# A change to a kernel

A Trainium2 kernel in raw Bass. Each change is traced through the code before it is run; then its result is given, and at the end why.

## The inputs

From the reference program:

~~~python
D_MODEL = 1024
BATCH = 1
SEQ = 256
DEPTH = 2
HEAD_DIM = 64
N_HEADS = D_MODEL // HEAD_DIM
SB_HEADS = N_HEADS // 4
DIL_HEADS = N_HEADS - SB_HEADS
DIL_PATTERNS = ((128, 1), (512, 4), (2048, 16))
DIL_GROUP_HEADS = DIL_HEADS // len(DIL_PATTERNS)
OUT_WIDTH = (SB_HEADS + DIL_GROUP_HEADS) * HEAD_DIM
BLOCK = 128
N_BUCKETS = 32
MAX_DISTANCE = 2048
D_FF = 2816
RWKV_HEAD = 64
RWKV_HEADS = D_MODEL // RWKV_HEAD
D_DECAY_LORA = 64
D_AAA_LORA = 64
D_GATE_LORA = 160
NORM_EPS = 1e-6
GN_EPS = 64e-5
NEG_INF = -1e30
N_EVEN = (DEPTH + 1) // 2
N_ODD = DEPTH // 2
GRID_W = 64
CTX_LEN = 256
Q_BLOCK = 128
ROPE_THETA = 10000.0
EPS = 1e-6
N_MOD = 6
N_BRANCH = 3
CONV_DIM = 512
CONV_WIDTH = 31
MLA_HEADS = 8
MLA_Q_RANK = 384
MLA_KV_RANK = 256
MLA_NOPE = 64
MLA_ROPE = 32
MLA_V = 64
MLA_QK = MLA_NOPE + MLA_ROPE
GQA_HEADS = 8
GQA_KV_HEADS = 2
GQA_HEAD_DIM = 64
GQA_GROUP = GQA_HEADS // GQA_KV_HEADS
FFN_CONV_WIDTH = 3
MLA_SCALE = MLA_QK ** -0.5
def setup_inputs(seed=0):
    out = dict(first_inputs(seed))
    for name, value in second_inputs(seed + 1).items():
        if name != "x":
            out[name + "_2"] = value
    return out
def setup_inputs(seed=0):
    import zlib
    import numpy as np
    out = dict(_drawn_inputs(seed))
    spreads = {}
    factors = {'attn_q_norm': 7.578,
     'attn_k_norm': 7.41,
     'rw_w1': 8.0,
     'rw_w2': 8.0,
     'rw_a1': 3.104,
     'rw_a2': 3.08,
     'rw_kk': 5.546,
     'rw_lnx_g': 2.925,
     'rw_lnx_b': 8.0,
     'ctx_2': 4.494,
     'b_mod_2': 5.698,
     'g_norm1_2': 8.0,
     'g_norm2_2': 3.517,
     'b_gate_2': 8.0,
     'conv_dw_b_2': 8.0,
     'conv_ln_g_2': 8.0,
     'conv_ln_b_2': 8.0,
     'g_q_a_2': 8.0,
     'w_q_b_2': 3.815,
     'g_kv_a_2': 8.0,
     'g_mla_q_2': 8.0,
     'g_mla_k_2': 8.0,
     'g_gqa_q_2': 8.0,
     'g_gqa_k_2': 8.0,
     'ffn_dw_b_2': 8.0}
    for name, (base, spread) in spreads.items():
        noise = np.random.default_rng([zlib.crc32(name.encode()), seed]).standard_normal(out[name].shape)
        drawn = base * np.exp(spread * noise) if base else spread * noise
        out[name] = __import__('jax').numpy.asarray(drawn.astype(out[name].dtype))
    for name, factor in factors.items():
        out[name] = (out[name] * factor).astype(out[name].dtype)
    return out
~~~

## The kernel

This version passes the check below. Parts that the changes do not touch are left out, as marked.

~~~python
from contextlib import ExitStack
import concourse.bass as bass
import concourse.mybir as mybir
import numpy as np
F32 = mybir.dt.float32
F32R = mybir.dt.float32r
BF16 = mybir.dt.bfloat16
ALU = mybir.AluOpType
ACT = mybir.ActivationFunctionType
AX_X = mybir.AxisListType.X
P = 128
D = 1024
KT = D // P
S = 256
NT = S // P
HD = 64
# ... lines 17 to 23 left out
RW_HEADS = 16
# ... lines 25 to 27 left out
MH, NOPE, ROPE, QK = 8, 64, 32, 96
GH, GKV = 8, 2
# ... lines 30 to 37 left out
RING = 3
# ... lines 39 to 147 left out
    def take(self, blocks=1):
# ... lines 149 to 160 left out
def build(nc, d, out, ffn_tiles, stream_tiles):
    tiles = d["weights"].shape[0]
    ctx = ExitStack()
    with ctx:
# ... lines 165 to 192 left out
        ps = ctx.enter_context(nc.psum_tensor("ps", [P, 8, 512], F32))
# ... lines 194 to 196 left out
        def C(name, n=P):
            return const[:, CCOL[name]:CCOL[name] + n]
# ... lines 199 to 206 left out
        sq = carve(0, KT, S)
# ... lines 208 to 300 left out
        sq_g = carve(5240, 5, S)
# ... lines 302 to 314 left out
        HEADS = MH + GH
# ... lines 316 to 363 left out
        def _(pool):
# ... lines 365 to 398 left out
            for c in range(NT):
# ... lines 400 to 428 left out
        def _(pe):
            w = Weights(pe, ring, loaded, s["freed"])
            mm_n = [0]
            def warm(bank, count, cols=S):
                for _ in range(count):
                    pe.matmul(ps[:, bank, 0:cols], C("ones"), const[:, 0:cols], start=True, stop=True)
            def norm(n):
                for k in range(KT):
                    if k % 2 == 0:
                        pe.wait_ge(s["sq_ready"], QUARTERS * n + k // 2 + 1)
                    mm = pe.matmul(ps[:, 4, 0:S], C("ones"), norm_sq[:, k, :], start=(k == 0), stop=(k == KT - 1))
                mm.then_inc(s["ss_ready"], 1)
            def pairs(count, kt, rhs, h_need=None):
                for p in range(count):
                    if mm_n[0] >= 4:
                        pe.wait_ge(s["mm_evac"], mm_n[0] - 3)
                    for m in range(2):
                        for k in range(kt):
                            if h_need is not None and p == m == 0 and k % 2 == 0:
# ... lines 448 to 460 left out
            def ffn(n, h_need):
                base, t0, u0 = n * FPAIRS, ffn_tiles[n], n * FTILES
                assert w.n == t0 * BLOCKS
                warm(3, 1)
# ... lines 465 to 470 left out
                def product(t, b, into, high, low, start, stop):
                    wh, wl = [w_parts[:, (t0 + t) % 2, part, b * P:(b + 1) * P] for part in range(2)]
                    first = pe.matmul(into, wh, high, start=start, stop=False, skip_group_check=True)
                    pe.matmul(into, wh, low, start=False, stop=False, skip_group_check=True)
                    return first, pe.matmul(into, wl, high, start=False, stop=stop, skip_group_check=True)
                def project(t, i, bank):
                    for m in range(2):
                        arrived(t, i, m)
                        for k in range(KT):
                            first, mm = product(t, m * KT + k, ps[:, bank, m * S:(m + 1) * S], h_parts[:, 0, k, :], h_parts[:, 1, k, :],
                                                k == 0, k == KT - 1)
                            if m == k == 0:
                                first.then_inc(s["freed"], 1)
                    return mm
                def first_gate():
                    for m in range(2):
                        pe.wait_ge(s["w_high"], 2 * u0 + m + 1)
                        into = ps[:, 0, m * S:(m + 1) * S]
                        part = lambda which, k: w_parts[:, t0 % 2, which, (m * KT + k) * P:(m * KT + k + 1) * P]
                        for k in range(KT):
                            if m == 0 and k % 2 == 0:
                                warm(3, 1 if k else 5 if n >= 4 else 4)
                                pe.wait_ge(s["h_high"], QUARTERS * n + k // 2 + 1)
                            mm = pe.matmul(into, part(0, k), h_parts[:, 0, k, :], start=(k == 0), stop=False, skip_group_check=True)
# ... lines 495 to 497 left out
                        for k in range(KT):
                            pe.matmul(into, part(1, k), h_parts[:, 0, k, :], start=False, stop=False, skip_group_check=True)
                        for k in range(KT):
                            if m == 0 and k % 2 == 0:
                                pe.wait_ge(s["h_low"], QUARTERS * n + k // 2 + 1)
                            mm = pe.matmul(into, part(0, k), h_parts[:, 1, k, :], start=False, stop=(k == KT - 1), skip_group_check=True)
                    return mm
                def down(t, i, buf, j, last=False):
                    pe.wait_ge(s["act_ready"], base + j + 1)
                    for r in range(2):
                        arrived(t, i, r)
                        cols = slice(r * S, (r + 1) * S)
                        for m in range(KT):
                            first, mm = product(t, r * KT + m, ps[:, 4 + m // 2, (m % 2) * S:(m % 2 + 1) * S],
                                                act_parts[:, buf, 0, cols], act_parts[:, buf, 1, cols], False, last and r == 1)
                            if r == m == 0:
                                first.then_inc(s["freed"], 1)
# ... lines 515 to 532 left out
            def split_block():
# ... lines 534 to 540 left out
                high, low = [half_parts[:, (halves[0] - 1) % 3, part, b:b + P] for part in range(2)]
# ... lines 542 to 553 left out
            def split_row():
                high, _, opens = split_block()
                for _ in range(3):
                    split_block()
# ... lines 558 to 570 stand in the diff
                for _ in range(count):
                    split_one((0, 1))
            def split_opening(i):
                for m in range(2):
# ... lines 575 to 577 left out
                    blocks = [split_block() for _ in range(KT)]
                    for k, (high, low, opens) in enumerate(blocks):
                        if m == 0 and k % 2 == 0:
                            warm((mm_n[0] + 2) % 4, 1 if k else 8)
# ... lines 582 to 584 left out
                    for k, (high, low, opens) in enumerate(blocks):
# ... lines 586 to 588 left out
                    for k, (high, low, opens) in enumerate(blocks):
# ... lines 590 to 594 left out
            def attention():
                split_opening(0)
                split_one((0, 1))
                distance_bias()
                split_one((0, 1))
# ... lines 600 to 608 left out
                split_one((0, 1))
                split_one((0, 1))
                split_one((0, 1))
# ... lines 612 to 626 left out
                split_one((0, 1))
                spread_norms(0)
                split_one((0, 1))
# ... lines 630 to 632 left out
                for i in range(SB_HEADS):
                    pe.matmul(ps[:, 4 + i, 0:S], tri, z_sp[:, i, 0:S], start=True, stop=False, skip_group_check=True)
                    pe.matmul(ps[:, 4 + i, P:S], C("ones"), z_sp[:, i, S:SBW], start=False, stop=True, skip_group_check=True)
                    mm = pe.matmul(ps[:, 4 + i, S:SBW], tri, z_sp[:, i, S:SBW], start=True, stop=True)
                mm.then_inc(s["sb_cum"], 1)
                def value(g, steps):
                    for k in steps:
                        high, low, opens = split_row()
                        for t in range(NT):
# ... lines 642 to 645 left out
                def order_biases(b):
                    if b >= 2:
                        pe.wait_ge(s["flip_used"], b - 1)
                    pe.matmul(ps[:, 2 + b % 2, :], C("flip"), flipped[:, 2 * b:2 * b + 2, :].rearrange("p n w -> p (n w)"),
# ... lines 650 to 661 left out
                def scores(js):
# ... lines 663 to 665 left out
                    for g in range(3):
                        for part in range(2):
                            for j in js:
                                at, r, hh = 1 + 3 * ((j + 1) % 2) + g, rows_of(j), GROUP * g + j
                                q, k = qk[r, 4 + hh // 2, :], qk[r, 10 + hh // 2, :]
                                if part == 0:
# ... lines 672 to 676 left out
                def turn(j):
                    pe.wait_ge(s["dl_p"], j + 1)
                    for g in range(3):
                        for c in range(3):
                            cols = slice(c * P, (c + 1) * P)
                            mm = pe.transpose(ps[:, 1 + 3 * ((j + 1) % 2) + g, cols], logit[:, j % 2, g, cols], C("ident"))
                    mm.then_inc(s["dl_t"], 1)
                def weigh(js):
                    for j in js:
                        pe.wait_ge(s["dl_pt"], j + 1)
                    for g in range(3):
                        for tt in range(NT):
                            for j in js:
                                o, c = ps[rows_of(j), 7, (j // 2) * S:(j // 2 + 1) * S], S + (GROUP * g + j) * HD
                                mm = pe.matmul(o[:, tt * P:S], val[:, tt, c:c + HD], probT[:, j % 2, g, tt * S:(S, SBW)[tt]], start=(g == tt == 0),
                                               stop=(g == 2 and tt == 1), skip_group_check=True)
                                if g == 2 and tt == 1:
                                    mm.then_inc(s["dl_o"], 1)
# ... lines 695 to 708 left out
                weigh((0, 1))
                pe.wait_ge(s["sb_w"], 1)
                for two in ((0, 1), (2, 3)):
                    for tt in range(NT):
# ... lines 713 to 719 left out
                weigh((2, 3))
                warm(1, 3)
                pe.wait_ge(s["merged_low"], 1)
                for p in range(4):
                    for m in range(2):
                        into = ps[:, p, m * S:(m + 1) * S]
                        blocks = [split_block() for _ in range(4)]
                        if p or m:
                            for k, (high, low, opens) in enumerate(blocks):
# ... lines 729 to 731 left out
                        for k, (high, low, opens) in enumerate(blocks):
# ... lines 733 to 736 left out
                        for k, (high, low, opens) in enumerate(blocks):
# ... lines 738 to 740 left out
                        for k, (high, low, opens) in enumerate(blocks):
# ... lines 742 to 745 left out
            def rwkv():
# ... lines 747 to 750 left out
                column = lambda m, half=0: slice(m * P + half * HD, m * P + P if half is None else m * P + (half + 1) * HD)
# ... lines 752 to 832 left out
                for i, src in enumerate((rw_k, rw_b)):
                    for m in range(KT):
                        mm = pe.transpose(ps[:, 4 + 2 * i + m // 4, (m % 4) * P:(m % 4 + 1) * P], src[:, m, 0:P], C("ident"))
# ... lines 836 to 842 left out
                for t in range(NT):
                    for m in range(KT):
                        mm = pe.transpose(ps[:, 2 * t + m // 4, (m % 4) * P:(m % 4 + 1) * P], rw_vT[:, m, t * P:(t + 1) * P], C("ident"))
# ... lines 846 to 959 left out
                for p in range(4):
                    pe.wait_ge(*((s["rw_ys"], 3) if p < 2 else (s["rw_ys2"], 1)))
                    pe.matmul(ps[:, 4 + p, :], C("head_ones"), y[:, 2 * p:2 * p + 2, :].rearrange("p m t -> p (m t)"), start=True, stop=True)\
# ... lines 963 to 1002 left out
            def stream(t):
                i, full, slot = t["i"], t["full"], t["slot"]
                flat = lambda v: v.rearrange("p a b -> p (a b)")
                split_opening(i + 1)
                if full:
                    split_one((0, 1))
                    split_one((0, 1))
                    split_pairs(2)
                else:
                    split_one((1,))
                split_one((0,))
                pe.wait_ge(s["mm_evac"], mm_n[0] - 3)
                wv = [split_block() for _ in range(KT)]
                for tt in range(NT):
# ... lines 1017 to 1020 left out
                mm_n[0] += 1
                if full:
                    split_pairs(2)
                halves_of = lambda v, tt: v[..., tt * P:(tt + 1) * P]
# ... lines 1025 to 1044 stand in the diff
                    pe.wait_ge(s["mm_evac"], mm_n[0] - 3)
                    for m in range(2):
                        for k in range(2):
                            mm = pe.matmul(ps[:, mm_n[0] % 4, m * S:(m + 1) * S], w.take(), kva[:, k, :], start=(k == 0), stop=(k == 1))
# ... lines 1049 to 1052 left out
                for k in range(2):
                    wv = w.take(4)
                    for tt in range(NT):
# ... lines 1056 to 1058 left out
                            mm.then_inc(s["mm_ready"], 1)
                mm_n[0] += 2
                gates_at = lambda: split_pairs(2)
                ones_q = C("ones")[0:QK, 0:QK]
# ... lines 1063 to 1073 stand in the diff
                pe.wait_ge(s["mk_sq"], i + 1)
                for b in range(4):
                    mm = pe.matmul(ps[0:QK, 4 + b, :], ones_q, flat(sq[0:QK, 2 * b:2 * b + 2, :]), start=True, stop=True)
                mm.then_inc(s["mk_ss"], 1)
# ... lines 1078 to 1080 left out
                gates_at()
                if t["rope"]:
                    r = 2 * t["layer"]
                    pe.wait_ge(s["mk_std"], i + 1)
                    for b in range(4):
                        mm = pe.matmul(ps[0:QK, 4 + b, :], rot_m, flat(q_m[0:QK, 2 * b:2 * b + 2, :]), start=True, stop=True)
                    mm.then_inc(s["rot_m_done"], 1)
                    gates_at()
# ... lines 1089 to 1092 left out
                    pe.matmul(ps[:, 6, 0:S], rot_g, k_g[:, slot:slot + S], start=True, stop=True).then_inc(s["rot_m_done"], 1)
                    gates_at()
                    pe.wait_ge(s["mk_normed"], i + 1)
                    pe.wait_ge(s["rot_used"], r + 2)
                    for b in range(4):
                        mm = pe.matmul(ps[0:QK, 4 + b, :], rot_m, k_m[0:QK, 2 * b:2 * b + 2, slot:slot + S], start=True, stop=True)
                    mm.then_inc(s["rot_m_done"], 1)
                    split_pairs(3)
                else:
                    split_pairs(7)
                keys = slot + S
                base = HEADS * n
                def head(j):
                    if j < MH:
                        return q_m[0:QK, j, :], k_m[0:QK, j, 0:keys], j // 2, j % 2
                    b, half = (j - MH) // 2, (j - MH) % 2
# ... lines 1109 to 1111 left out
                def scores(j):
# ... lines 1113 to 1115 left out
                    for tt in range(NT):
                        mm = pe.matmul(ps[:, two_banks(j) + tt, 0:keys], q[:, tt * P:(tt + 1) * P], k, start=True, stop=True)
                    mm.then_inc(s["at_s"], 1)
                def turn(j):
                    pe.wait_ge(s["at_p"], base + j + 1)
                    for c in range(keys // P):
                        for tt in range(NT):
                            mm = pe.transpose(ps[:, two_banks(j) + c // 2, (c % 2) * S + tt * P:(c % 2) * S + (tt + 1) * P],
                                              prob[:, j % 2, tt, c * P:(c + 1) * P], C("ident"))
# ... lines 1125 to 1131 stand in the diff
                            _, _, b, half = head(i)
                            o = ps[half * HD:(half + 1) * HD, 6 + b // 2, (b % 2) * S:(b % 2 + 1) * S]
                            v = v_m[:, c, i * HD:(i + 1) * HD] if i < MH else v_g[:, c, half * HD:(half + 1) * HD]
                            mm = pe.matmul(o, v, pT[i % 4][:, c, :], start=(c == 0), stop=(c == keys // P - 1), skip_group_check=True)
                            if c == keys // P - 1:
                                mm.then_inc(s["at_o"], 1)
                chunks = range(keys // P)
                parts_of = [chunks[:len(chunks) // 2], chunks[len(chunks) // 2:]]
# ... lines 1140 to 1156 stand in the diff
                pe.wait_ge(s["glu_in"], 4 * (n + 1))
                for k in range(4):
                    mm = pe.matmul(ps[:, 4, 0:S], C("ones"), conv[:, k, :], start=(k == 0), stop=(k == 3))
                mm.then_inc(s["glu_sum"], 1)
# ... lines 1161 to 1173 left out
                for k in range(4):
                    mm = pe.matmul(ps[:, 5, 0:S], C("ones"), sq[:, k, :], start=(k == 0), stop=(k == 3))
                mm.then_inc(s["glu_ss"], 1)
                branch(2, grouped_parts)
                warm(6, 4)
# ... lines 1179 to 1206 left out
            for t in STREAMS:
                warm(3, {0: 0, 1: 3, 2: 3, 3: 8}[t["i"]])
# ... lines 1209 to 1213 left out
        def _(actv):
# ... lines 1215 to 1217 left out
            def norm(n, src, need):
                count = need[1]
                for p in range(QUARTERS):
                    if need[0] in (s["x_ready"], s["c_ready"]):
                        actv.wait_ge(need[0], QUARTERS * (count - 1) + p + 1)
                    elif p == 0:
# ... lines 1224 to 1233 left out
            def splitter(n):
                t0 = ffn_tiles[n]
                def high(t, i=0):
                    at, to = (t0 + t) % RING, (t0 + t) % 2
# ... lines 1238 to 1240 left out
                    for cols in (slice(0, TILE // 2), slice(TILE // 2, TILE)):
                        a(w_parts[:, to, 0, cols], ring[:, at, cols], ACT.Copy).then_inc(s["w_high"], 1)
# ... lines 1243 to 1251 left out
            def ffn(n, h_need):
                base = n * FPAIRS
                high, _, begin = splitter(n)
                def step(j, buf, i, t, tiles=3, first=False):
                    actv.wait_ge(s["gate_ready"], base + j + 1)
                    if not first:
# ... lines 1258 to 1262 left out
                step(0, 0, 0, 2, tiles=2, first=True)
# ... lines 1264 to 1266 left out
                step(1, 1, 0, 4, first=True)
# ... lines 1268 to 1277 left out
            def high_halves(t, upto):
                while halves[0] < t["half"] + upto:
                    u = halves[0]
                    tile, half = divmod(t["halves"][u - t["half"]], 2)
                    tile += t["tile"]
                    actv.wait_ge(loaded[tile % RING], 16 * (tile // RING + 1))
                    if u >= 3:
                        actv.wait_ge(s["half_used"], u - 1)
                    a(half_parts[:, u % 3, 0, :], ring[:, tile % RING, half * HALF:(half + 1) * HALF], ACT.Copy).then_inc(s["half_high"], 1)
                    halves[0] += 1
            def attention():
# ... lines 1289 to 1292 left out
                def pair(p):
                    high_halves(t, 2 * p + 4)
# ... lines 1295 to 1306 left out
                def exponentials(j):
                    actv.wait_ge(s["dl_max"], j + 1)
                    L = logit[:, j % 2]
                    a(L[:, :, 0:P], L[:, :, 0:P], ACT.Exp, bias=mx[:, j % 2, 0:1], accum_out=den[:, j % 2, 0:1])
                    a(L[:, :, P:SBW], L[:, :, P:SBW], ACT.Exp, bias=mx[:, j % 2, 1:2], accum_out=den[:, j % 2, 1:2])\
                        .then_inc(s["dl_e"], 1)
# ... lines 1313 to 1323 left out
                high_halves(t, 9)
# ... lines 1325 to 1333 left out
                high_halves(t, 19)
# ... lines 1335 to 1337 left out
                high_halves(t, 21)
# ... lines 1339 to 1344 left out
                high_halves(t, 23)
# ... lines 1346 to 1364 left out
                high_halves(t, 28)
            def rwkv(h_need):
                mm0 = mm_n[0]
                def evac(dst, func, bias=0.0, last=True, rows=P, m=None, incs=1):
                    actv.wait_ge(s["mm_ready"], mm_n[0] + 1)
                    src = ps[0:rows, mm_n[0] % 4, :]
                    src = src.rearrange("p (m t) -> p m t", m=2) if m is None else src[:, m * S:(m + 1) * S]
# ... lines 1372 to 1395 left out
                for m in range(KT):
# ... lines 1397 to 1402 left out
                    a(AR[:, m, :, 0, :], src.rearrange("p (c t) -> p c t", c=NT), ACT.Identity, scale=V("k_k", m))
# ... lines 1404 to 1425 left out
                a(rw_v, ps[:, 0:4, :].rearrange("p (c b) t -> p c (b t)", c=NT), ACT.Copy).then_inc(s["rw_v_turned"], 1)
# ... lines 1427 to 1465 left out
            def conv_ffn(n, t):
                base, at = n * FPAIRS, (n - 4) * FPAIRS
                high, _, _ = splitter(n)
                def step(j, buf, i, t, first=False):
# ... lines 1470 to 1473 left out
                    if not first:
# ... lines 1475 to 1478 left out
                    if not first:
# ... lines 1480 to 1484 left out
                step(0, 0, 0, 2, first=True)
                high(3)
                step(1, 1, 0, 4, first=True)
# ... lines 1488 to 1496 left out
            def ahead(t):
                bank = mm_n[0] - t["mm"]
                if bank in t["ends"]:
                    high_halves(t, min(t["ends"][bank] + 2, 20 if bank <= 10 and t["full"] else len(t["halves"])))
            def stream(t):
                i, full, slot, l = t["i"], t["full"], t["slot"], t["layer"]
                def evac(dst, func=ACT.Copy, bias=0.0, last=True, rows=slice(0, P), cols=slice(0, 512), fold=2, square=None, squared=None, gain=None):
# ... lines 1504 to 1508 left out
                    if square is not None:
# ... lines 1510 to 1512 left out
                    if gain is not None:
# ... lines 1514 to 1519 left out
                evac(kva, square=sq[:, 0:2, :])
                if full:
                    for k in range(3):
                        cols = slice(k % 2 * S, (k % 2 + 1) * S)
                        evac(qa[:, k, :], cols=cols, fold=0, square=sq[:, 2 + k, :], gain=V("g_q_a", 3 * l + k), last=(k == 1))
                ahead(t)
                actv.wait_ge(s["mm_ready"], mm_n[0] + 1)
                a(k_m[NOPE:QK, :, slot:slot + S], ps[NOPE:QK, mm_n[0] % 4, S:2 * S].unsqueeze(1).broadcast_to((ROPE, MH, S)), ACT.Copy)\
                    .then_inc(s["mm_evac"], 1)
                mm_n[0] += 1
                if full:
                    for p in range(2):
                        evac(q_g[:, 2 * p:2 * p + 2, :], square=sq_g[:, 2 * p:2 * p + 2, :], gain=V("g_gqa_q", l))
                if i == 3:
                    actv.wait_ge(s["mk_normed"], 3)
                evac(k_g[:, slot:slot + S], cols=slice(0, S), fold=0, square=sq_g[:, 4, :], squared="in_sq")
                ahead(t)
                actv.wait_ge(s["mm_ready"], mm_n[0] + 1)
                a(v_g[:, slot // P:slot // P + NT, :], ps[:, mm_n[0] % 4, :].rearrange("p (m t) -> p m t", m=2)[:, :, 0:P], ACT.Copy)\
# ... lines 1539 to 1543 left out
                if full:
                    high_halves(t, 19)
                actv.wait_ge(s["in_ss"], i + 1)
# ... lines 1547 to 1549 left out
                if full:
                    evac(glu[:, 0:2, TAPS // 2:TAPS // 2 + S])
                    evac(glu[:, 2:4, TAPS // 2:TAPS // 2 + S])
                    for p in range(MH // 2):
                        evac(q_m[0:QK, 2 * p:2 * p + 2, :], rows=slice(0, QK), square=sq[0:QK, 2 * p:2 * p + 2, :],
                             squared="mq_sq" if p == MH // 2 - 1 else None, gain=V("g_mla_q", l)[0:QK])
                if full:
                    high_halves(t, 22)
                for p in range(MH // 4):
                    evac(k_m[0:NOPE, 4 * p:4 * p + 3:2, slot:slot + S], rows=slice(0, NOPE), last=False)
                    evac(k_m[0:NOPE, 4 * p + 1:4 * p + 4:2, slot:slot + S], rows=slice(NOPE, P))
                for tt in range(NT):
                    evac(v_m[:, slot // P + tt, :], fold=0)
                def merge_gates(first, count):
                    for m in range(2 * first, 2 * (first + count)):
                        evac(gates[:, m, :], ACT.Sigmoid, bias=V("b_gate", 24 * l + m), cols=slice((m % 2) * S, (m % 2 + 1) * S), fold=0,
                             last=m % 2 == 1)
# ... lines 1567 to 1572 stand in the diff
                if full:
                    merge_gates(0, 2)
                    actv.wait_ge(s["q_summed"], n + 1)
                    a(q_scale, q_sum[:, 0:2 * HEADS], ACT.Sqrt)
                actv.wait_ge(s["in_normed"], 2 * i + 2)
                actv.wait_ge(s["mk_ss"], i + 1)
                root(std_flat, sums, QK).then_inc(s["mk_std"], 1)
# ... lines 1580 to 1584 left out
                keys, base = slot + S, HEADS * n
                two_banks = lambda j: 2 * ((j + 2) % 3)
                def exponentials(j):
                    actv.wait_ge(s["at_max"], base + j + 1)
                    if j >= 2:
                        actv.wait_ge(s["at_t"], base + j - 1)
                    for tt in range(NT):
                        ins = a(prob[:, j % 2, tt, 0:keys], ps[:, two_banks(j) + tt, 0:keys], ACT.Exp, bias=nmax[:, j % 4, tt:tt + 1],
                                scale=q_scale[:, 2 * j + tt:2 * j + tt + 1], accum_out=rden[:, j % 2, tt:tt + 1])
                    ins.then_inc(s["at_e"], 1)
                exponentials(0)
                exponentials(1)
                for j in range(HEADS):
                    actv.wait_ge(s["at_t"], base + j + 1)
                    if j >= 4:
# ... lines 1600 to 1610 stand in the diff
                actv.wait_ge(s["glu_ss"], n + 1)
                root(std[:, 0, 0:S], ps[:, 5, 0:S], CONV).then_inc(s["glu_std"], 1)
                high_halves(t, 52)
                actv.wait_ge(s["glu_norm"], n + 1)
# ... lines 1615 to 1618 left out
                high_halves(t, 55)
                for p in range(4):
                    high_halves(t, min(56 + p, 58))
                    actv.wait_ge(s["branch_sum"], 4 * n + p + 1)
                    a(branch_parts[0][:, 2 * p:2 * p + 2, :], branches[:, 2 * p:2 * p + 2, :], ACT.Copy).then_inc(s["part_high"], 1)
                high_halves(t, 64)
# ... lines 1625 to 1634 left out
            high_halves(FIRST, 2)
# ... lines 1636 to 1648 left out
            for t in STREAMS:
                high_halves(t, 2)
# ... lines 1651 to 1656 left out
        def _(dve):
# ... lines 1658 to 1666 left out
            def splitter(n):
# ... lines 1668 to 1670 left out
                def low(t, i=0):
                    at, to = (t0 + t) % RING, (t0 + t) % 2
                    for half in range(2):
                        cols = slice(half * TILE // 2, (half + 1) * TILE // 2)
                        dve.wait_ge(s["w_high"], 2 * (u0 + t) + half + 1 + 12 * i)
                        minus(w_parts[:, to, 1, cols], ring[:, at, cols], w_parts[:, to, 0, cols]).then_inc(s["w_low"], 1)
# ... lines 1677 to 1682 left out
                def activation(j, buf, gate, up, first):
                    whole = act[:, buf].rearrange("p r t -> p (r t)")
                    link(tt(whole, up, gate, ALU.mult))
                    if not first:
# ... lines 1687 to 1699 left out
            def ffn(n, then=None):
# ... lines 1701 to 1713 left out
                def step(j, buf, i, t, first=False, mod=False):
                    opens = first and t == 1
# ... lines 1716 to 1720 left out
                    activation(j, buf, silu_g[:, buf, :], ps[:, 2 * buf + 1, :], first)
# ... lines 1722 to 1730 left out
                step(0, 0, 0, 1, first=True)
                step(1, 1, 0, 4, first=True)
# ... lines 1733 to 1765 left out
            def lows(t, upto):
                while halves[0] < t["half"] + upto:
                    u = halves[0]
                    tile, half = divmod(t["halves"][u - t["half"]], 2)
                    dve.wait_ge(s["half_high"], u + 1)
                    stt(out=half_parts[:, u % 3, 1, :], in0=ring[:, (t["tile"] + tile) % RING, half * HALF:(half + 1) * HALF], scalar=1.0,
                        in1=half_parts[:, u % 3, 0, :], op0=ALU.mult, op1=ALU.subtract).then_inc(s["half_low"], 1)
                    halves[0] += 1
            def attention():
# ... lines 1775 to 1783 left out
                ones = C("ident", RW_HEADS)[0:RW_HEADS].unsqueeze(2).broadcast_to((RW_HEADS, RW_HEADS, HD))
                link.mark(nc.vector.tensor_copy(spread[0].rearrange("p (n c) -> p n c", n=RW_HEADS), ones))
# ... lines 1786 to 1866 left out
            def rwkv(mm0):
# ... lines 1868 to 1897 left out
                        link.mark(nc.vector.tensor_tensor_scan(cum[:, NT * m + c, 1:P + 1], C("ones"), rw_b[:, m, c * P:(c + 1) * P], 0.0,
                                                               ALU.mult, ALU.add))
# ... lines 1900 to 1914 left out
                def spread_table(i):
                    ones = C("ident", RW_HEADS)[0:RW_HEADS].unsqueeze(2).broadcast_to((RW_HEADS, RW_HEADS, HD))
# ... lines 1917 to 1963 left out
                def chunk(c):
# ... lines 1965 to 1972 left out
                    for b in range(NB):
                        dve.wait_ge(s["top_C"], 6 * c + b + 1)
                        first = Tn[b][0:HD, :, 0:HD]
                        tt(first, first, parts(ps[0:HD, 4 + 2 * (b % 2), 0:S], 4), ALU.add)
# ... lines 1977 to 2026 left out
            def mod_norm(n, src, gain, l, cond, first):
                sc = 24 * first + KT
# ... lines 2029 to 2032 left out
                if first:
# ... lines 2034 to 2040 left out
            def conv_ffn(n, t):
# ... lines 2042 to 2047 left out
                def step(j, buf, i, t, first=False):
# ... lines 2049 to 2064 left out
                    opens = first and t == 1
# ... lines 2066 to 2072 left out
                    activation(j, buf, silu_g[:, buf, :], tc[buf][:, 2:4, :].rearrange("p r t -> p (r t)"), first)
# ... lines 2074 to 2077 left out
                step(0, 0, 0, 1, first=True)
                step(1, 1, 0, 4, first=True)
# ... lines 2080 to 2087 left out
                if t["i"] < 3:
                    lows(STREAMS[t["i"] + 1], 2)
                for m in range(KT):
                    if m == KT - 2:
                        dve.wait_ge(s["down_done"], base + FPAIRS)
                    elif m % 2 == 0:
# ... lines 2094 to 2101 left out
            def stream(t, mm):
                i, full, slot, l = t["i"], t["full"], t["slot"], t["layer"]
                flat = lambda v: v.rearrange("p a b -> p (a b)")
                key = k_g[:, slot:slot + S]
                lows(t, 19 if full else 5)
                if full:
                    dve.wait_ge(s["in_ss"], i + 1)
                    rank, grouped = q_sum[:, 2 * HEADS:2 * HEADS + 2], q_sum[:, 2 * MH:2 * HEADS]
                    link.mark(ts(rank, ps[:, 5, 0:2], QK * NORM_EPS / QR, QK * NORM_EPS * NORM_EPS, ALU.mult, ALU.add))
# ... lines 2111 to 2117 left out
                if full:
                    lows(t, 20)
                link(nc.vector.reciprocal(stds[:, 1, :], stds[:, 1, :]))
                scale(key, V("g_gqa_k", l), stds[:, 1, :]).then_inc(s["in_normed"], 1)
                qf, kf = flat(q_m[0:QK]), k_m[0:QK, :, slot:slot + S]
                def depthwise_conv(blocks, taps=range(TAPS)):
                    for tap in taps:
                        for b in blocks:
# ... lines 2126 to 2129 left out
                            dve.wait_ge(link.sem, link.n - len(blocks) + 1 + (blocks.index(b) if tap == TAPS - 1 else 0))
# ... lines 2131 to 2133 left out
                            else:
                                link.mark(ins)
                if full:
                    n = FULL[i]
                    dve.wait_ge(s["glu_gated"], n + 1)
# ... lines 2139 to 2144 stand in the diff
                        .then_inc(s["q_summed"], 1)
                    for tap in range(19, 23):
                        lows(t, tap + 4)
                        depthwise_conv((0, 1, 2), range(tap, tap + 1))
                dve.wait_ge(s["mk_std"], i + 1)
                if not full:
                    lows(STREAMS[i + 1], 2)
                    open_stream(STREAMS[i + 1])
                def key_reciprocals(heads):
                    for j in heads:
                        link.mark(nc.vector.reciprocal(std_m[0:QK, j, :], std_m[0:QK, j, :]))
                        if full:
                            lows(t, 27 + j)
                        else:
                            lows(STREAMS[i + 1], 3 + j)
                def scale_keys():
                    link.wait()
                    scale(kf, V("g_mla_k", l)[0:QK], std_m[0:QK]).then_inc(s["mk_normed"], 1)
                if full:
                    link.mark(nc.vector.reciprocal(q_scale, q_scale))
                if not t["rope"]:
                    key_reciprocals(range(MH))
# ... lines 2167 to 2169 left out
                    for tap in range(23, TAPS):
                        depthwise_conv((0, 1, 2), range(tap, tap + 1))
                        lows(t, tap + 12)
                else:
# ... lines 2174 to 2177 left out
                    tt(sq[0:QK], fold(ps[0:QK, 4:8, :]), over(sin_m, QK, MH), ALU.mult).then_inc(s["rot_used"], 1)
                    key_reciprocals(range(4, MH))
                    scale_keys()
                    lows(t, 35)
                    link(tt(q_m[0:QK], q_m[0:QK], over(cos_m, QK, MH), ALU.mult))
                    lows(t, 36)
                    dve.wait_ge(s["rot_m_done"], 3 * l + 2)
                    link.mark(tt(sq_g[:, 0:4, :], fold(ps[:, 4:6, :]), over(sin_g, P, 4), ALU.mult))
                    tt(sq_g[:, 4, :], ps[:, 6, 0:S], sin_g, ALU.mult).then_inc(s["rot_used"], 1)
                    lows(t, 37)
                    dve.wait_ge(s["rot_used"], 2 * l + 1)
                    link(tt(qf, qf, flat(sq[0:QK]), ALU.add))
                    lows(t, 38)
                    link.mark(tt(q_g, q_g, over(cos_g, P, 4), ALU.mult))
                    link(tt(key, key, cos_g, ALU.mult))
                    lows(t, 39)
                    dve.wait_ge(s["rot_m_done"], 3 * l + 3)
                    link.mark(tt(sq[0:QK], fold(ps[0:QK, 4:8, :]), over(sin_m, QK, MH), ALU.mult))
                    lows(t, 40)
                    dve.wait_ge(s["mk_normed"], i + 1)
                    link(tt(kf, kf, over(cos_m, QK, MH), ALU.mult))
                    lows(t, 41)
                    dve.wait_ge(s["rot_used"], 2 * l + 2)
                    tt(flat(q_g), flat(q_g), flat(sq_g[:, 0:4, :]), ALU.add)
                    tt(key, key, sq_g[:, 4, :], ALU.add)
                    lows(t, 42)
                    tt(kf, kf, sq[0:QK], ALU.add)
                nc.vector.memset(rden, 0.0).then_inc(s["roped"], 1)
                lows(t, 44)
                keys, base = slot + S, HEADS * n
# ... lines 2208 to 2211 left out
                    link(nc.vector.tensor_reduce(m, ps[:, two_banks(j):two_banks(j) + 2, 0:keys], AX_X, ALU.max))
                    stt(out=m, in0=m, scalar=-1.0, in1=q_scale[:, 2 * j:2 * j + 2], op0=ALU.mult, op1=ALU.mult).then_inc(s["at_max"], 1)
                def low_part(number, into, whole, ms=slice(0, 4)):
                    dve.wait_ge(s["part_high"], 7 * n + number)
# ... lines 2216 to 2221 stand in the diff
                    link(nc.vector.reciprocal(rden[:, j % 2, :], rden[:, j % 2, :]))
                    for q in range(NT):
                        ins = ts(prob[:, j % 2, q, 0:keys], prob[:, j % 2, q, 0:keys], rden[:, j % 2, q:q + 1], None, ALU.mult)
                    ins.then_inc(s["at_p"], 1)
                    if j == MH + 2:
                        low_part(1, latent_parts, attended)
                    if j + 2 < HEADS:
                        row_max(j + 2)
                    if t["rope"] and j < MH:
                        depthwise_conv((0, 1, 2), range(23 + j, 24 + j))
                    elif t["rope"]:
# ... lines 2233 to 2240 stand in the diff
                link.wait()
                tt(flat(sq[:, 0:4, :]), flat(conv), flat(conv), ALU.mult).then_inc(s["glu_sq"], 1)
                low_part(2, grouped_parts, attended)
                lows(t, 47)
                pair_of = lambda p: slice(2 * p, 2 * p + 2)
                for at_b, b in enumerate((1, 2, 0)):
                    for p in range(4):
# ... lines 2248 to 2264 left out
                        if at_b < 2 or p < 3:
                            lows(t, 48 + 4 * at_b + p)
# ... lines 2267 to 2272 left out
                for p in range(4):
                    lows(t, min(60 + 2 * p, 64))
# ... lines 2275 to 2287 left out
            ffn(0, then=lambda: lows(FIRST, 2))
# ... lines 2289 to 2296 left out
            ffn(3, then=lambda: lows(STREAMS[0], 2))
# ... lines 2298 to 2317 left out
def stream_blocks(a, l, full):
    cuts, at = {}, 0
# ... lines 2320 to 2325 left out
    cuts["kr"] = np.pad(cuts["kr"], ((0, 0), (NOPE, P - QK)))
    q_b = a["w_q_b_2"][l].reshape(QR, MH, QK)
    kv_b = a["w_kv_b_2"][l].reshape(KVR, MH, NOPE + HD)
# ... lines 2329 to 2334 left out
    out += [blocks_of(q_b[:, j]) for j in range(MH)] + keys
    out += [blocks_of(m) for m in (cuts["merge"], a["w_mla_o_2"][l], go, a["w_conv_out_2"][l], a["w_out_2"][l])]
    return out + [padding(out)]
def padding(blocks):
    return np.zeros((-sum(len(b) for b in blocks) % BLOCKS, P, P), np.float32)
# ... lines 2340 to 2360 left out
    for l, full in ((0, True), (0, True), (1, False), (1, True)):
# ... lines 2362 to 2374 left out
def pack_vectors(a):
# ... lines 2376 to 2384 left out
    for n, m in (("g_mla_q", "g_mla_q_2"), ("g_mla_k", "g_mla_k_2")):
        rows[n] = np.pad(a[m], ((0, 0), (0, P - QK)))
# ... lines 2387 to 2408 left out
~~~

## The check

Each version is built for the chip and then run in the instruction-level simulator with its race detector on. The run must end, and the outputs must be finite and agree with the reference within bounds. A version can fail by a data race, a semaphore race, a deadlock, NaN or inf, wrong values, a read of memory that it has not written, or a refusal by the build. The simulator fills memory that was never written with NaN and refuses most reads of bytes that still belong to an earlier tile.

## Change 1, to the kernel above

~~~diff
--- before.py
+++ after.py
@@ -558,13 +558,15 @@
                 at = (w.n - 4) % (BLOCKS // 2) * P
                 high, low = [half_parts[:, (halves[0] - 1) % 3, part, at:at + 4 * P] for part in range(2)]
                 return high, low, opens
-            def split_one(blocks):
+            def split_one(blocks, among=None):
                 free_bank()
                 for m in blocks:
                     for k in range(KT):
                         high, low, opens = split_block()
                         xh, xl = stream_high[:, k, :], stream_low[:, k, :]
                         mm = three(ps[:, mm_n[0] % 4, m * S:(m + 1) * S], ((high, xh), (high, xl), (low, xh)), opens, k == 0, k == KT - 1)
+                        if among is not None:
+                            among(m * KT + k)
                 mm.then_inc(s["mm_ready"], 1)
                 mm_n[0] += 1
             def split_pairs(count):
@@ -1025,20 +1027,24 @@
                 pe.wait_ge(s["in_sq"], i + 1)
                 for k in range(2):
                     mm = pe.matmul(ps[:, 4, 0:S], C("ones"), sq[:, k, :], start=(k == 0), stop=(k == 1))
+                key_ss = pe.matmul(ps[:, 7, 0:S], C("head_ones"), sq_g[:, 4, :], start=True, stop=True)
                 if full:
-                    for tt in range(NT):
-                        for k in range(3):
+                    def query_sums(at):
+                        if at < 6:
+                            tt, k = at // 3, at % 3
                             pe.matmul(ps[:, 5, tt:tt + 1], halves_of(sq[:, 2 + k, :], tt), C("ones", 1), start=(k == 0), stop=(k == 2))
-                    for b in range(4):
-                        for tt in range(NT):
-                            at = 2 + 4 * b + tt
-                            pe.matmul(ps[:, 5, at:at + 3:2], halves_of(sq_g[:, b, :], tt), C("head_ones")[:, 0:P:HD], start=True, stop=True)
-                pe.matmul(ps[:, 7, 0:S], C("head_ones"), sq_g[:, 4, :], start=True, stop=True).then_inc(s["in_ss"], 1)
-                if full:
-                    split_pairs(2)
+                        elif at < 14:
+                            b, tt = (at - 6) // 2, at % 2
+                            to = 2 + 4 * b + tt
+                            mm = pe.matmul(ps[:, 5, to:to + 3:2], halves_of(sq_g[:, b, :], tt), C("head_ones")[:, 0:P:HD], start=True, stop=True)
+                            if at == 13:
+                                mm.then_inc(s["in_ss"], 1)
+                    split_one((0, 1), among=query_sums)
+                    split_pairs(1)
                     for p in range(MH // 2):
                         one([(0, slice(0, QK)), (1, slice(0, QK))], 3, lambda k: qa[:, k, :])
                 else:
+                    key_ss.then_inc(s["in_ss"], 1)
                     warm(5, 7)
                 pe.wait_ge(s["in_normed"], 2 * i + 1)
                 for p in range(MH // 4):
@@ -1063,11 +1069,12 @@
                 if full:
                     n = FULL[i]
                     pe.wait_ge(s["mq_sq"], n + 1)
-                    for j in range(MH):
-                        for tt in range(NT):
-                            mm = pe.matmul(ps[:, 6, 2 * j + tt:2 * j + tt + 1], halves_of(sq[0:QK, j, :], tt), C("ones", 1)[0:QK], start=True, stop=True)
-                    mm.then_inc(s["mq_ss"], 1)
-                    gates_at()
+                    def head_sums(at):
+                        mm = pe.matmul(ps[:, 6, at:at + 1], halves_of(sq[0:QK, at // 2, :], at % 2), C("ones", 1)[0:QK], start=True, stop=True)
+                        if at == 2 * MH - 1:
+                            mm.then_inc(s["mq_ss"], 1)
+                    split_one((0, 1), among=head_sums)
+                    split_pairs(1)
                     pe.wait_ge(s["q_summed"], n + 1)
                 else:
                     warm(6, 5)
@@ -1125,7 +1132,7 @@
                     mm.then_inc(s["at_t"], 1)
                 def weigh(j, part):
                     pe.wait_ge(s["at_pt"], base + j + 2)
-                    if j == MH:
+                    if j == MH and 0 in part:
                         pe.wait_ge(s["part_low"], 7 * n + 1)
                     for c in part:
                         for i in (j, j + 1):
@@ -1140,17 +1147,18 @@
                 pe.wait_ge(s["roped"], n + 1)
                 scores(0)
                 split_pairs(1)
+                warm(6, 2)
                 pe.wait_ge(s["mm_evac"], mm_n[0])
                 scores(1)
                 scores(2)
+                warm(6, 2 if slot else 3)
                 for j in range(HEADS):
                     turn(j)
                     first = j - j % 2 - 2
-                    if first == MH:
-                        if j % 2:
-                            weigh(first, chunks)
-                    elif first >= 0:
+                    if first >= 0:
                         weigh(first, parts_of[j % 2])
+                    else:
+                        warm(6, 2 if slot else 1)
                     if j + 3 < HEADS:
                         scores(j + 3)
                 weigh(HEADS - 2, chunks)
@@ -1567,6 +1575,7 @@
                 std_flat, sums = std_m[0:QK].rearrange("p m t -> p (m t)"), ps[0:QK, 4:8, :].rearrange("p b t -> p (b t)")
                 if full:
                     n = FULL[i]
+                    high_halves(t, 23)
                     actv.wait_ge(s["mq_ss"], n + 1)
                 actv.wait_ge(s["mm_evac"], mm_n[0])
                 a(sq[0:QK], k_m[0:QK, :, slot:slot + S], ACT.Square).then_inc(s["mk_sq"], 1)
@@ -1600,11 +1609,11 @@
                         actv.wait_ge(s["at_o"], base + j - 3)
                     a(pT[j % 4][:, 0:keys // P, :], ps[:, two_banks(j):two_banks(j) + keys // S, :].rearrange("p b (c t) -> p (b c) t", c=2), ACT.Copy)\
                         .then_inc(s["at_pt"], 1)
-                    if j + 2 < HEADS:
-                        exponentials(j + 2)
                     if j == MH + 1:
                         actv.wait_ge(s["at_o"], base + MH)
                         a(latent_parts[0][:], attended, ACT.Copy).then_inc(s["part_high"], 1)
+                    if j + 2 < HEADS:
+                        exponentials(j + 2)
                 actv.wait_ge(s["at_o"], base + HEADS)
                 a(grouped_parts[0][:], attended, ACT.Copy).then_inc(s["part_high"], 1)
                 high_halves(t, 50)
@@ -2139,6 +2148,7 @@
                     depthwise_conv((0, 1, 2), range(13))
                     lows(t, 22)
                     depthwise_conv((0, 1, 2), range(13, 19))
+                    lows(t, 23)
                     dve.wait_ge(s["mq_ss"], n + 1)
                     by_head = lambda v: v.rearrange("p (j t) -> p j t", t=NT)
                     tt(by_head(q_sum[:, 0:2 * MH]), by_head(ps[:, 6, 0:2 * MH]), rank.unsqueeze(1).broadcast_to((P, MH, NT)), ALU.add)\
@@ -2216,6 +2226,7 @@
                     stt(out=into[1][:, ms, :], in0=whole[:, ms, :], scalar=1.0, in1=into[0][:, ms, :], op0=ALU.mult, op1=ALU.subtract)\
                         .then_inc(s["part_low"], 1)
                 row_max(0)
+                lows(t, 46)
                 row_max(1)
                 for j in range(HEADS):
                     dve.wait_ge(s["at_e"], base + j + 1)
@@ -2233,8 +2244,6 @@
                         depthwise_conv((3,), range(4 * (j - MH), min(4 * (j - MH) + 4, TAPS)))
                     else:
                         depthwise_conv((3,), range(2 * j, min(2 * j + 2, TAPS)))
-                    if j == 2:
-                        lows(t, 46)
                 dve.wait_ge(s["glu_sum"], n + 1)
                 for b in range(4):
                     link.mark(stt(out=conv[:, b, :], in0=ps[:, 4, 0:S], scalar=-1.0 / CONV, in1=conv[:, b, :], op0=ALU.mult, op1=ALU.add))
~~~

### Trace

1. The hunks in order.
   - `split_one` gains `among`, called with `m * KT + k`, which is 0..15.
   - The sums behind `in_ss` (bank 5, reading `sq` and `sq_g`) move inside a `split_one`. The bank 7 key sum goes first, and the increment moves to step 13, or onto `key_ss` when not full.
   - The sums behind `mq_ss` (bank 6) move inside the first gate `split_one`.
   - `weigh` waits for `part_low` only with chunk 0.
   - Heads 8 and 9 are weighed in two parts, and `warm(6, ...)` is added before and inside the head loop.
   - ACT gains `high_halves(t, 23)` before `mq_ss`, and its latent copy moves ahead of `exponentials(j + 2)`.
   - DVE gains `lows(t, 23)`, and `lows(t, 46)` moves between `row_max(0)` and `row_max(1)`.

2. Half tiles. `product` takes 16 blocks per tile, so a half holds 8 blocks. Split halves of a full stream: opening 2, two `split_one` 4, `split_pairs(2)` 4, `split_one((0,))` 1, `wv` 1, `split_pairs(2)` 4. That makes 16. The new `split_one` with `query_sums` therefore uses halves 16 and 17, and `split_pairs(1)` uses 18 and 19. The `one` calls and key blocks use `take` (24 + 8 + 8 = 40 blocks, five whole halves), so gates start at split half 20. The check `lows(t, 20)`, `lows(t, 22)` agrees.

3. Can `in_ss` hang? It now fires after half 17 has been partly used, at step 13. ACT before its wait runs `high_halves(t, 19)`, and DVE runs `lows(t, 19)`; both cover halves 0..18. The wait `half_used >= u - 1` before overwriting slot `u % 3` fits an increment at a half's first product, the `opens` argument; the increment itself is left out. For half 18 it then asks for the first product of half 16, which PE issues after `in_sq` and `free_bank`. `in_sq` comes from the `k_g` evacuation, earlier on ACT. Bank counter at that point: 1 + 2 + 2 + 1 + 1 + 2 = 9, so a wait of the form `mm_n[0] - 3` needs 6 evacuations. ACT has evacuated `kva`, the two `qa` banks, two `q_g`, `k_g` and `v_g`, which is 7. No part of this needs `in_ss`.

4. Values of the query sums. At 0..5 the pairs (tt, k) run (0,0),(0,1),(0,2),(1,0),(1,1),(1,2). At 6..13, b = 0..3 and tt = 0,1 (6 and 8 are even, so `at % 2` gives 0 first), with `to` = 2,3,6,7,10,11,14,15. These are the old columns in the old order. The group on column 0 ends before column 1's `start` clears the bits of bank 5, as the Trainium skill's PSUM page requires of groups that both use `start` in one bank × quadrant. The weight products sit in bank `mm_n % 4`, 0..3, so neither clears the other's bits.

5. Does `in_ss` still cover banks 4 and 7? `key_ss` and the `sq[:, k]` products are issued before step 13, and the TensorE page says matmuls complete in program order. In the non-full case `key_ss` is itself last. Could `sq` be overwritten while `query_sums` still reads it? The printed ACT writers of `sq[0:QK]` that follow, the `q_m` evacuations and then the Square of `k_m`, stand after `actv.wait_ge(s["in_ss"], i + 1)`. The `sq_g` writes of DVE come after its own `in_ss` wait. Pool's lines are left out.

6. `mq_ss`: `head_sums` runs at = 0..15, head `at // 2`, half `at % 2`, column `at`, equal to the old `2 * j + tt`; the increment falls at 15, needing all of halves 20 and 21. DVE has `lows(t, 22)`, ACT `high_halves(t, 22)`. The added `high_halves(t, 23)` makes half 22, which needs the first product of half 20. PE gets there after the evacuation of the first key bank and after `mq_sq` from the `q_m` evacuations; the key and value evacuations precede that line on ACT. DVE's `lows(t, 23)` then needs only that high part. It closes without needing `mq_ss`.

7. After `mq_ss`: PE's `split_pairs(1)` uses halves 22 and 23. Low 23 comes at tap 20 (`lows(t, 24)`), after DVE has issued `q_summed`. PE waits for `q_summed` only after that pair, so the order is consistent. ACT's high 23 is expected from `ahead` in the gate evacuations (end 22, plus 2); the call inside `evac` is left out. The Square into `sq` stays behind `mq_ss`, so the late `head_sums` reads are covered.

8. Heads 8 and 9. For j = 10, `first` = 8 and PE calls `weigh(8, parts_of[0])`; for j = 11, `parts_of[1]`. With 2 chunks the parts are (0) and (1); with 4, (0,1) and (2,3). Chunk 0 is in the first part, so `if j == MH and 0 in part` keeps the wait, and the second call follows it on the same queue.
   Who raises `part_low`? DVE at j = 10 does `low_part(1, ...)` after `at_p` of head 10, and waits for `part_high`. ACT raises that at j = 9, after `at_o >= base + 8`, which PE gives at j = 9 with `weigh(6, parts_of[1])`. Head 10's exponentials were issued at ACT's j = 8, so `turn(10)` is not blocked.

9. Does ACT's moved wait form a cycle? At j = 9 ACT holds `exponentials(11)` until `at_o` reaches base + 8. PE's `turn(9)` and `weigh(6, ...)` need heads up to 9 only. `turn(11)` comes later. Ring `pT[i % 4]`: copy 12 overwrites slot 0 and waits for `at_o >= base + 9`, which head 8's last chunk gives at PE's j = 11, before `turn(12)`. At j = 11 the pair 8, 9 finishes before `weigh(10, ...)` starts at j = 12, so no `start` clears an open group in its quadrants.

10. `warm(6, ...)`: bank 6 is written before `weigh(0, ...)`, at j = 0 and 1 (`first` = -2) and before the loop. Last readers of bank 6 are the rotary DVE read of `ps[0:QK, 4:8, :]` or ACT's root of `sums`; PE has waited for `roped`, raised by DVE's later memset, and without rope that follows `mk_std`. The first `weigh` product on each region has `start=(c == 0)`, so the warm values vanish.

11. `lows(t, 46)` before `row_max(1)`: it needs high 44 and 45. The ACT head loop as printed contains no `high_halves`, yet the earlier code needed these during head 2, so they stand before `exponentials(0)`. High 45 needs the first product of half 43, in `split_pairs(1)` after `scores(0)`; its lows are in `lows(t, 44)`. Neither needs `row_max(1)`, and `row_max(0)` is already issued.

12. Operands: every moved matmul keeps its SBUF inputs and PSUM output, and all nested names are bound before the call. No fault survived. The riskiest access is `weigh(8, parts_of[0])` overwriting latent results in bank 6 one turn earlier; `pe.wait_ge(s["part_low"], 7 * n + 1)` closes it. The remaining risk lies in lines left out, mainly `evac` and Pool. The forecast is a pass.

Verdict before the run: it passes the check (chance of passing: 86 in 100).

### Result

The version passed the check. It also gave the right result on a Trainium2 chip.

## Why change 1 passed

A near version deadlocked:

~~~text
DeadlockException: Deadlock detected!
simulate(): machine quiescent with 30 timeline(s) still parked — deadlock:
  core 0 I-13485: parked on SemWait { wait: SyncWait { sync_type: semaphore, id: 216, ant_name: Some("half_used"), wait_mode: sem_ge_imm, wait_value: Some(49), wait_reg: None }, receive_overhead_ns: 8 }
  core 0 I-16944: parked on SemWait { wait: SyncWait { sync_type: semaphore, id: 214, ant_name: Some("half_high"), wait_mode: sem_ge_imm, wait_value: Some(51), wait_reg: None }, receive_overhead_ns: 7 }
[cut]
~~~

From that version to this one:

~~~diff
--- before.py
+++ after.py
@@ -1563,5 +1563,5 @@
                              squared="mq_sq" if p == MH // 2 - 1 else None, gain=V("g_mla_q", l)[0:QK])
                 if full:
-                    high_halves(t, 23)
+                    high_halves(t, 22)
                 for p in range(MH // 4):
                     evac(k_m[0:NOPE, 4 * p:4 * p + 3:2, slot:slot + S], rows=slice(0, NOPE), last=False)
@@ -1576,4 +1576,5 @@
                 if full:
                     n = FULL[i]
+                    high_halves(t, 23)
                     actv.wait_ge(s["mq_ss"], n + 1)
                 actv.wait_ge(s["mm_evac"], mm_n[0])
@@ -2147,6 +2148,6 @@
                     depthwise_conv((0, 1, 2), range(13))
                     lows(t, 22)
+                    depthwise_conv((0, 1, 2), range(13, 19))
                     lows(t, 23)
-                    depthwise_conv((0, 1, 2), range(13, 19))
                     dve.wait_ge(s["mq_ss"], n + 1)
                     by_head = lambda v: v.rearrange("p (j t) -> p j t", t=NT)
~~~

The tightest spot is the weight half that the sums now share. Half `u` may be written only after `actv.wait_ge(s["half_used"], u - 1)`, so half 22 of a stream needs half 20's first product. That product is in `split_one((0, 1), among=head_sums)`, which PE issues after two key banks and two value banks. Banks rotate by `mm_n[0] % 4`, so that gate takes the first key bank again, and PE needs ACT's `k_m` evacuation first.

Here ACT keeps `high_halves(t, 22)` before those evacuations (half 21 needs only half 19) and calls `high_halves(t, 23)` after the `v_m` evacuations, ahead of `mq_ss`.

The near version had `high_halves(t, 23)` ahead of them. ACT stood on half 22 while PE stood on ACT. Its message fits: `half_used` at 49 gives u = 50, `half_high` at 51 gives the same half. With 28 halves before the first stream, as attention's `high_halves(t, 28)` suggests, that is half 22. The first wait is likely ACT's and the second DVE's; PE's entry is cut. DVE's moved `lows(t, 23)` is a follower: it cannot run until ACT writes that half. The rule comes from the code.

The trace in hindsight. Step 6 decided it: half 22 needs half 20's first product, and the key and value evacuations "precede that line on ACT". Recounted, 24 + 8 + 8 blocks make five halves and the gates start at split half 20, so this holds. The message shows the failure when that order is reversed. Some rest on left-out lines: step 7 on `ahead` being called by the gate evacuations, step 11 on where high halves 44 and 45 are made, step 5 on Pool. The pass settles in the simulator that these halves arrive and that the split weighing of heads 8 and 9 does not stall; the chip run gave the right result too.

To carry over. When a prefetch into a ring of weight halves is moved earlier on one engine, find the product that frees its slot, and check that the consumer can reach that product without an evacuation that stands behind the prefetch on the same engine.
